# A change to a kernel

A Trainium2 kernel in Tile for eight cores. Each change is traced through the code before it is run; then its result is given, and at the end why.

## The inputs

From the reference program:

~~~python
D_MODEL = 1024
BATCH = 1
SEQ = 512
DEPTH = 2
HEAD_DIM = 64
NA_HEADS = 8
DIFF_HEADS = 4
GQA_Q_HEADS = 8
GQA_KV_HEADS = 2
BRANCH_WIDTH = 512
N_BRANCHES = 3
D_FF = 2816
GRID_W = 64
NA_WIN_ROWS = 8
NA_WIN_COLS = 16
WINDOW = 128
BLOCK = 128
T5_BUCKETS = 32
T5_MAX_DIST = 128
T5_HEADS = DIFF_HEADS + GQA_Q_HEADS
NEG_INF = -1e30
EPS = 1e-6
PROJ_SPLITS = (
    NA_HEADS * HEAD_DIM, NA_HEADS * HEAD_DIM, NA_HEADS * HEAD_DIM,
    DIFF_HEADS * 2 * HEAD_DIM, DIFF_HEADS * 2 * HEAD_DIM, DIFF_HEADS * 2 * HEAD_DIM,
    GQA_Q_HEADS * HEAD_DIM, GQA_KV_HEADS * HEAD_DIM, GQA_KV_HEADS * HEAD_DIM,
)
W_IN_COLS = sum(PROJ_SPLITS)
PROJ_OFFSETS = tuple(sum(PROJ_SPLITS[:i + 1]) for i in range(len(PROJ_SPLITS) - 1))
kernel_name = "hybrid_parallel_gated_encoder"
_drawn_inputs = setup_float32
def setup_float32(seed: int = 0) -> dict:
    key = jax.random.key(0)
    ks = jax.random.split(key, 16)
    def nrm(k, shape, scale):
        return jax.random.normal(k, shape, jnp.float32) * scale
    return {
        "x": nrm(ks[0], (BATCH, SEQ, D_MODEL), 1.0),
        "w_in": nrm(ks[1], (DEPTH, D_MODEL, W_IN_COLS), D_MODEL ** -0.5),
        "w_branch": nrm(ks[2], (DEPTH, N_BRANCHES, BRANCH_WIDTH, D_MODEL), BRANCH_WIDTH ** -0.5),
        "w_gate": nrm(ks[3], (DEPTH, D_MODEL, N_BRANCHES * D_MODEL), D_MODEL ** -0.5),
        "b_gate": nrm(ks[4], (DEPTH, N_BRANCHES * D_MODEL), 0.02),
        "w_o": nrm(ks[5], (DEPTH, D_MODEL, D_MODEL), D_MODEL ** -0.5),
        "norm_g": 1.0 + nrm(ks[6], (DEPTH, 3, D_MODEL), 0.02),
        "final_g": 1.0 + nrm(ks[7], (D_MODEL,), 0.02),
        "ffn_w_gate": nrm(ks[8], (DEPTH, 2, D_MODEL, D_FF), D_MODEL ** -0.5),
        "ffn_w_up": nrm(ks[9], (DEPTH, 2, D_MODEL, D_FF), D_MODEL ** -0.5),
        "ffn_w_down": nrm(ks[10], (DEPTH, 2, D_FF, D_MODEL), D_FF ** -0.5),
        "na_rpb": nrm(ks[11], (DEPTH, NA_HEADS, 2 * NA_WIN_ROWS - 1, 2 * NA_WIN_COLS - 1), 0.1),
        "diff_lambda": nrm(ks[12], (DEPTH, 4, HEAD_DIM), 0.1),
        "diff_subln_g": 1.0 + nrm(ks[13], (DEPTH, 2 * HEAD_DIM), 0.02),
        "gqa_sink": nrm(ks[14], (DEPTH, GQA_Q_HEADS), 0.5),
        "rel_bias_table": nrm(ks[15], (T5_BUCKETS, T5_HEADS), 0.1),
    }
def setup_float32(seed=0):
    import zlib
    import numpy as np
    out = dict(_drawn_inputs(seed))
    spreads = {}
    factors = {'b_gate': 8.0,
     'final_g': 2.855,
     'na_rpb': 6.242,
     'diff_lambda': 2.699,
     'diff_subln_g': 4.578,
     'gqa_sink': 8.0}
    for name, (base, spread) in spreads.items():
        noise = np.random.default_rng([zlib.crc32(name.encode()), seed]).standard_normal(out[name].shape)
        drawn = base * np.exp(spread * noise) if base else spread * noise
        out[name] = __import__('jax').numpy.asarray(drawn.astype(out[name].dtype))
    for name, factor in factors.items():
        out[name] = (out[name] * factor).astype(out[name].dtype)
    return out
def setup_inputs():
    return {k: jnp.asarray(v).astype(jnp.bfloat16) for k, v in setup_float32(0).items()}
~~~

## The kernel

This version passes the check below. Parts that the changes do not touch are left out, as marked.

~~~python
import math
import ml_dtypes
import numpy as np
from concourse import bass, mybir
BF = mybir.dt.bfloat16
F32 = mybir.dt.float32
ALU = mybir.AluOpType
ACT = mybir.ActivationFunctionType
GROUPS = [list(range(8))]
EPS = 1e-6
HT = 256
NEG = -1e30
# ... lines 13 to 47 left out
def kernel(tc, ins, outs):
# ... lines 49 to 65 left out
    ):
        def psum(dtype=F32, n=512):
            return pp.tile([128, n], dtype, tag="ps", name="ps")
        def bc_cols(ap, n):
            return ap.unsqueeze(1).broadcast_to([ap.shape[0], n, ap.shape[1]])
        xa = [sp.tile([128, 2, 1024], BF, tag=f"got{s}", bufs=1, name="xa") for s in range(2)]
        def load_x(s):
            for b in range(2):
                t0 = s * HT + b * 128
                sy.dma_start(out=xa[s][:, b, :], in_=ins["x"][0, t0 : t0 + 128, :])
# ... lines 76 to 85 left out
        def wdma(out, in_):
# ... lines 87 to 94 left out
            queue.append(i)
# ... lines 96 to 177 left out
            wgt[l] = g
        def load_out(l):
            a = wp.tile([128, 8, 128], BF, name=f"wac{l}")
            wdma(a[0:64], ins["w_branch"][l, 0].rearrange("(r p) m -> p r m", p=64))
            wdma(a[64:128], ins["w_branch"][l, 2].rearrange("(r p) m -> p r m", p=64))
            b_ = wp.tile([128, 4, 128], BF, name=f"wbb{l}")
            wdma(b_[:], ins["w_branch"][l, 1].rearrange("(r p) m -> p r m", p=128))
            o = wp.tile([128, 8, 128], BF, name=f"wo{l}")
            for k in range(0, 8, 4):
                wdma(
                    o[:, k : k + 4, :],
                    ins["w_o"][l][k * 128 : k * 128 + 512, :].rearrange("(r p) m -> p r m", p=128),
                )
            wac[l], wbb[l], wo[l] = a, b_, o
        ones = kp.tile([128, 128], BF, name="ones")
        v.memset(ones[:], 1.0)
        wake = sp.tile([128, 512], BF, tag="ptn", bufs=3, name="wake")
        v.memset(wake[:], 0.0)
        ps = psum()
        for _ in range(8):
            te.matmul(ps[:], lhsT=ones[:], rhs=wake[:], start=True, stop=True)
        inv = kp.tile([8, 1], BF, name="inv")
        v.memset(inv[:], 1.0 / 1024)
        onef = kp.tile([128, 8], F32, name="onef")
        v.memset(onef[:], 1.0)
        mhalf = kp.tile([128, 2], F32, name="mhalf")
        v.memset(mhalf[:], -0.5)
        scrap = kp.tile([128, 1], F32, name="scrap")
        def warm_table(func):
            sc.activation(scrap[:], mhalf[:, 0:1], func)
        warm_table(ACT.Silu)
        identf = kp.tile([128, 128], F32, name="identf")
        xres = [kp.tile([128, HT], F32, name=f"xres{s}") for s in range(2)]
        g32 = kp.tile([128, 7], F32, name="g32")
        hg32 = kp.tile([128, 7], F32, name="hg32")
        xgo = {}
        class Half:
# ... lines 215 to 221 stand in the diff
            te.transpose(ps[:, 0:7], graw[:], ident[0:7, 0:7])
            v.tensor_copy(g32[:], ps[:, 0:7])
            v.tensor_scalar(hg32[:], g32[:], 0.5, None, ALU.mult)
            pt = psum(BF, 1024)
            for b in range(4):
                te.transpose(pt[:, b * 128 : (b + 1) * 128], xin[:, b, :], ident[:])
            for s in range(2):
                sc.copy(xres[s][:], pt[:, s * HT : (s + 1) * HT])
                next_xg(s, 1)
        def next_xg(s, gi):
            t = sp.tile([128, HT], F32, tag=f"xgo{s}", bufs=1, name="xgo")
            v.tensor_scalar(t[:], xres[s][:], g32[:, gi : gi + 1], None, ALU.mult)
            xgo[s] = t
        gk = kp.tile([128, 8], F32, name="gk")
        def first_g():
            ps = psum(BF, 1024)
            te.transpose(ps[:, 0:8], grow[:], ident[0:8, 0:8])
            v.tensor_copy(gk[:], ps[:, 0:8])
        def first(s):
            o = Half()
            def turn_x():
                o.bank = [psum(BF, 1024) for _ in range(2)]
                for k in range(8):
                    for b in range(2):
                        c0 = (k % 4) * HT + b * 128
                        te.transpose(
                            o.bank[k // 4][:, c0 : c0 + 128], xa[s][:, b, k * 128 : (k + 1) * 128], ident[:]
                        )
            def scale_x():
                o.xg = sp.tile([128, 8, HT], BF, tag=f"xg{s}", bufs=1, name="xg")
                for k in range(8):
                    src = o.bank[k // 4][:, (k % 4) * HT : (k % 4 + 1) * HT]
                    if k in (0, 1, 2, 3, 7):
                        v.tensor_scalar(o.xg[:, k, :], src, gk[:, k : k + 1], None, ALU.mult)
                    else:
                        sc.activation(o.xg[:, k, :], src, ACT.Copy, scale=gk[:, k : k + 1])
            def sum_x(b):
                if b == 0:
                    o.ss = sp.tile([128, 2], F32, tag=f"rct{s}", bufs=1, name="ss")
                junk = sp.tile([128, 1024], BF, tag=f"yac{s}", bufs=1, name="junk")
                sc.activation(junk[:], xa[s][:, b, :], ACT.Square, scale=1.0 / 32, accum_out=o.ss[:, b : b + 1])
            def norm_x():
                t = sp.tile([128, 2], F32, tag=f"rcu{s}", bufs=1, name="rcu")
                gp.tensor_scalar(t[:], o.ss[:], EPS, None, ALU.add)
                o.rc = sp.tile([128, 2], F32, tag=f"rc{s}", name="rc")
                gp.tensor_tensor(o.rc[:], t[:], mhalf[:, 0:2], ALU.pow)
            def ssq():
                scale_x()
                sum_x(0)
            def last():
                sum_x(1)
                norm_x()
            o.red, o.ssq, o.last = turn_x, ssq, last
            o.sum_x, o.scale_x = sum_x, scale_x
            return o
        plan = [
            g.split()
            for g in (
                ["a0", "x0 a1"]
                + ["x1 y0", "m0 x0 y1", "m1 x1 a0", "x0 a1"]
                + ["x1 a0", "x0 a1"]
                + ["x1 y0", "m0 x0 y1", "m1 x1 a0", "f0 b0 b1 f1 f2"]
            )
        ]
        RING = 12
        FIN = ("xg0", "got1", "win")
        def landing(name):
            kind, s = name[0], int(name[1])
# ... lines 290 to 296 stand in the diff
            }[kind]
            pool = wp if tag == "win" else sp
# ... lines 299 to 304 stand in the diff
                self.dst = [(name, t) for name in names for t in landing(name)]
                self.block = tc.collective(
                    replica_groups=GROUPS,
                    shared_outs=[t[:] for _, t in self.dst],
                    sems=max(len(self.dst), 0 if opened else RING),
                    stream=f"g{stream}",
                )
                self.cc = self.block.__enter__()
                self.n = 0
        opened = []
        def open_next():
            if plan:
                opened.append(Group(plan.pop(0), len(plan) % 3))
        def send(name, src, mode="repeat", pattern="R p f -> S p R f"):
            m = opened[-1]
            (due, dst), sem = m.dst[m.n], m.cc.sems[m.n - len(m.dst)]
            assert due == name
            inc = m.cc.remote_dma_broadcast_einops(dst[:], src, remote_sem=sem, **{mode: pattern})
            m.cc.wait_inc(sem, inc, acquire=[dst[:]])
            m.n += 1
            if m.n == len(m.dst):
                m.block.__exit__(None, None, None)
                open_next()
            return dst
        def send_x(s, gi, o, src):
            msg = sp.tile([128, HT], BF, tag=f"msg{s}", bufs=1, name="msg")
            v.scalar_tensor_tensor(msg[:], src, hg32[:, gi : gi + 1], xgo[s][:], ALU.mult, ALU.add)
            o.xg = send(f"x{s}", msg[:])
        def add_term(s, gi, o, src):
            v.scalar_tensor_tensor(xres[s][:], src, 0.5, xres[s][:], ALU.mult, ALU.add)
            o.sq = sp.tile([128, HT], BF, tag=f"sq{s}", bufs=1, name="sq")
            sc.activation(o.sq[:], xres[s][:], ACT.Square)
            o.later = lambda: next_xg(s, gi + 1)
        def send_q(s, o):
            ps = psum()
            te.matmul(ps[:, 0:HT], lhsT=ones[:], rhs=o.sq[:], start=True, stop=True)
            row = sp.tile([1, HT], BF, tag=f"row{s}", bufs=1, name="row")
            sc.copy(row[:], ps[0:1, 0:HT])
            o.sg = send(f"x{s}", row[:], pattern="R p f -> S (R p) f")
        def rcol(s, o):
# ... lines 345 to 347 left out
            ps = psum()
# ... lines 349 to 353 left out
            v.tensor_scalar(t[:], ps[:, 0:2], EPS, None, ALU.add)
# ... lines 355 to 362 left out
        def rbc(s, dg):
            ps = psum()
# ... lines 365 to 369 left out
        def reduce_mm(got):
            ps = psum()
            for r_ in range(8):
                te.matmul(ps[:, 0:HT], lhsT=ident[:], rhs=got[:, r_, :], start=r_ == 0, stop=r_ == 7)
            return ps
        def ffn_half(s, l, i, inp, pend, first_=False, last=False, during_down=None):
            w, d = wgu[l, i], wd[l, i]
            banks, gus, sis, acts = {}, {}, {}, {}
            def up(j, e):
                if e == 0:
                    banks[j] = psum()
# ... lines 381 to 388 left out
            def up_rest():
                banks[2] = psum()
# ... lines 391 to 410 left out
            def turn_rest(t):
                pt = psum(BF, 1024)
                for b in range(2):
                    te.transpose(pt[0:96, b * 128 : (b + 1) * 128], t[b][:], ident[:])
                a = sp.tile([128, HT], BF, tag=f"act{s}2", bufs=1, name="act")
                sc.copy(a[0:96], pt[0:96, 0:HT])
                acts[2] = a
            def gu(j):
                t = sp.tile([128, 2, HT], BF, tag=f"gu{s}", bufs=2, name="gu")
                v.tensor_tensor(t[:], banks[j][:].rearrange("p (e t) -> p e t", e=2), bc_cols(r[:], 2), ALU.mult)
                si = sp.tile([128, HT], BF, tag=f"si{s}", bufs=2, name="si")
                sc.activation(si[:], t[:, 0, :], ACT.Silu)
                gus[j], sis[j] = t, si
            def fin(j):
                a = sp.tile([128, HT], BF, tag=f"act{s}{j}", bufs=1, name="act")
                v.tensor_tensor(a[:], sis[j][:], gus[j][:, 1, :], ALU.mult)
                acts[j] = a
            if first_:
                up(0, 0)
                up(0, 1)
                up_rest()
                rc = rcol(s, inp)
                dg = rdiag(s, rc)
                tr = act_rest(rc)
            else:
                up_rest()
                rc = rcol(s, inp)
                up(0, 0)
                dg = rdiag(s, rc)
                tr = act_rest(rc)
                if pend:
                    pend.early()
                up(0, 1)
            late = pend is not None and pend.late
            now = None if late else pend
            if now:
                now.pre()
            r = rbc(s, dg)
# ... lines 449 to 462 stand in the diff
            if last:
                fin(1)
            if now:
# ... lines 466 to 471 stand in the diff
                    for e in range(2):
                        c0 = (2 * q + e) * 128
                        te.matmul(
                            db[q][:, e * HT : (e + 1) * HT],
                            lhsT=d[0 : MS[j], j, c0 : c0 + 128],
                            rhs=acts[j][0 : MS[j], :],
                            start=j == 2 and e == 0,
                            stop=j == 1,
                            skip_group_check=True,
                        )
                    if j == 0 and q == 1:
                        fin(1)
                        if now:
# ... lines 485 to 496 stand in the diff
                if q == 3:
                    v.tensor_copy(dst[:, 0:HT], db[q][:, 0:HT])
                    sc.copy(dst[:, HT:512], db[q][:, HT:512])
                elif q == 1:
                    v.tensor_copy(dst, db[q][:])
                else:
                    sc.copy(dst, db[q][:])
            got = send(f"a{s}", part[:], "rearrange", "R p S f -> S p R f")
            if late:
                pend.later()
            return got
        def last_down(d, acts):
            gots = []
            for b in range(2):
                db = [psum(), psum()]
                for j in (2, 0, 1):
                    for m in range(8):
                        te.matmul(
                            db[m // 4][:, (m % 4) * 128 : (m % 4 + 1) * 128],
                            lhsT=d[0 : MS[j], j, m * 128 : m * 128 + 128],
                            rhs=acts[j][0 : MS[j], b * 128 : (b + 1) * 128],
                            start=j == 2 and m % 4 == 0,
                            stop=j == 1,
                            skip_group_check=True,
                        )
                part = sp.tile([128, 8, 128], BF, tag=f"part{b}", bufs=1, name="partb")
                sc.copy(part[:, 0:4, :].rearrange("p e t -> p (e t)"), db[0][:])
                v.tensor_copy(part[:, 4:8, :].rearrange("p e t -> p (e t)"), db[1][:])
                gots.append(send(f"b{b}", part[:], "rearrange", "R p S f -> S p R f"))
            return gots
        def own_turned():
            t = sp.tile([128, 4, 128], F32, tag="sx", bufs=4, name="xt")
            ps = psum()
            for b in range(4):
                te.transpose(
                    ps[:, b * 128 : (b + 1) * 128], xres[b // 2][:, (b % 2) * 128 : (b % 2 + 1) * 128], identf[:]
# ... lines 533 to 535 left out
        def final_tail(xt, blocks, got, ch):
            o, n = Half(), len(blocks)
            def red():
                o.ps = psum()
                for b in range(n):
                    for r_ in range(8):
                        te.matmul(
                            o.ps[:, b * 128 : (b + 1) * 128],
                            lhsT=got[:, r_, b * 128 : (b + 1) * 128],
                            rhs=ident[:],
                            start=r_ == 0,
                            stop=r_ == 7,
                        )
            def upd():
                y = sp.tile([128, n, 128], F32, tag="gr", bufs=3, name="y")
                for b, t in enumerate(blocks):
                    v.scalar_tensor_tensor(
                        y[:, b, :], o.ps[:, b * 128 : (b + 1) * 128], 0.5, xt[:, t, :], ALU.mult, ALU.add
                    )
                o.msg_ = sp.tile([128, n * 65], F32, tag=f"ymsg{ch % 2}", bufs=1, name="ymsg")
                v.tensor_tensor(
                    o.msg_[:, 0 : n * 64].bitcast(BF).rearrange("p (b f) -> p b f", b=n), y[:], bc_cols(gfr[:], n), ALU.mult
                )
                ss = o.msg_[:, n * 64 :]
                for b in range(n):
                    junk = sp.tile([128, 128], BF, tag="dsq", name="junk")
                    sc.activation(junk[:], y[:, b, :], ACT.Square, scale=1.0 / 32, accum_out=ss[:, b : b + 1])
                o.out = send(f"f{ch}", o.msg_[:])
            def norm():
                t = sp.tile([128, n], F32, tag=f"rcu{ch}", bufs=1, name="rf")
                ss = o.out[:, :, n * 64 :]
                for b in range(n):
                    junk = sp.tile([128, 8], F32, tag="jk8", bufs=2, name="junk")
                    v.tensor_tensor_reduce(
                        out=junk[:], in0=ss[:, :, b], in1=onef[:], scale=1.0, scalar=EPS,
                        op0=ALU.mult, op1=ALU.add, accum_out=t[:, b : b + 1],
                    )
                o.rc = sp.tile([128, n], F32, tag=f"rc{ch}", name="rf3")
                gp.tensor_tensor(o.rc[:], t[:], mhalf[:, 0:n], ALU.pow)
            def store():
                rc = o.rc
                for b, tb in enumerate(blocks):
                    res = sp.tile([128, 8, 128], BF, tag=("yac0", "yac1", "kk", "vt")[tb], bufs=1, name="res")
                    src = o.out[:, :, b * 64 : (b + 1) * 64].bitcast(BF)
                    v.tensor_scalar(res[:, 0:6, :], src[:, 0:6, :], rc[:, b : b + 1], None, ALU.mult)
                    sc.activation(res[:, 6:8, :], src[:, 6:8, :], ACT.Copy, scale=rc[:, b : b + 1])
                    sy.dma_start(
                        out=outs[0][0, tb * 128 : tb * 128 + 128, :], in_=res[:].rearrange("p r f -> p (r f)")
                    )
            o.red, o.later, o.store = red, upd, store
            o.norm = norm
            return o
        def tail(s, gi, mm, got=None):
            o = Half()
            def pre():
                if got is None:
# ... lines 592 to 599 stand in the diff
            def red():
                if got is None:
                    o.ps = mm()
            def msg():
                send_x(s, gi, o, o.ps[:, 0:HT])
            def upd():
# ... lines 606 to 612 stand in the diff
        def t5_vectors():
            for which, scr in ((0, scr_d), (1, scr_g)):
                vec = sp.tile([128, 1024], BF, tag=f"md{which}", bufs=1, name="vec")
                tb = tabs[:, which : which + 1].broadcast_to([33, 128])
                for hf in range(2):
                    ps = psum()
                    te.matmul(ps[:], lhsT=tb, rhs=onehot[:, hf * 512 : (hf + 1) * 512], start=True, stop=True)
                    sc.activation(vec[:, hf * 512 : (hf + 1) * 512], ps[:], ACT.Copy, scale=8.0)
                sy.dma_start(out=scr[0 : 128 * 1024].rearrange("(p j) -> p j", j=1024), in_=vec[:])
        def t5_load():
            nonlocal bdt, bgt
            bdt = kp.tile([128, 768], BF, name="bdt")
            sy.dma_start(
                out=bdt[:],
                in_=scr_d[127 : 127 + 128 * 1023].rearrange("(p j) -> p j", j=1023)[
                    :, bass.ds(((pid + 1) % 2) * 128, 768)
                ],
            )
            bgt = kp.tile([128, 384], BF, name="bgt")
            sy.dma_start(
                out=bgt[:], in_=scr_g[383 : 383 + 128 * 1023].rearrange("(p j) -> p j", j=1023)[:, 0:384]
            )
        def na_store(l):
            sy.dma_start(
                out=scr_n[l][:].rearrange("(r j) -> r j", j=465),
                in_=ins["na_rpb"][l, 0].rearrange("a b -> (a b)").unsqueeze(0).broadcast_to([REP, 465]),
            )
        def na_load(l):
            raw = sp.tile([128, 528], BF, tag=f"nraw{l}", bufs=1, name="nraw")
            for up in range(2):
                base = 480 - 31 * up
                sy.dma_start(
                    out=raw[64 * up : 64 * up + 64, 0:498],
                    in_=scr_n[l][base : base + 64 * 929].rearrange("(p j) -> p j", j=929)[:, 0:498],
                )
            nraw[l] = raw
        def na_end(l):
            nb = kp.tile([128, 15, 64], BF, name=f"nb{l}")
            for c0 in (0, 31, 62):
                n = min(31, 64 - c0)
                win_ = nraw[l][:, c0 : c0 + 465].rearrange("p (a b) -> p a b", b=31)[:, :, 0:n]
                v.scalar_tensor_tensor(
                    nb[:, :, c0 : c0 + n], win_, 8.0, bc_cols(namask[:, c0 : c0 + n], 15), ALU.mult, ALU.add
                )
            nab[l] = nb
        def scalars(l):
# ... lines 659 to 661 left out
            v.tensor_reduce(sm[:], pr[:], mybir.AxisListType.X, ALU.add)
# ... lines 663 to 670 left out
            ns = kp.tile([128, 1], F32, name=f"nsink{l}")
            v.tensor_scalar(ns[:], sinkr[:, l : l + 1], -1.0, None, ALU.mult)
            nsink[l] = ns
        def lambdas():
            for l in range(2):
# ... lines 676 to 679 left out
                v.scalar_tensor_tensor(nl[:], ex[:, 1:2], -lam_init, ex[:, 0:1], ALU.add, ALU.subtract)
                neglam[l] = nl
        lamsm = {}
        sx_g = [kp.tile([128, 400], F32, name=f"sxg{t}") for t in range(4)]
        def score_tile(name):
            return sp.tile([128, 512], F32, tag="sx", bufs=4, name=name)
        def ttr(ps, bias, init, out_s):
            nm = sp.tile([128, 1], F32, tag="nm", bufs=16, name="nm")
            v.tensor_tensor_reduce(
                out=out_s, in0=ps, in1=bias, scale=-0.125, scalar=init, op0=ALU.add, op1=ALU.min, accum_out=nm[:]
            )
            return nm
        def expo(out_s, n, nm, tag):
            p = sp.tile([128, 512], BF, tag="p" + tag, bufs=3, name="p")
            den = sp.tile([128, 1], F32, tag="den", bufs=12, name="den")
            sc.activation(p[:, 0:n], out_s[:, 0:n], ACT.Exp, bias=nm[:], scale=-1.0, accum_out=den[:])
            return p, den
        def diag(den, extra=None):
            ri = sp.tile([128, 1], F32, tag="ri", bufs=12, name="ri")
            v.reciprocal(ri[:], den[:])
            dg = sp.tile([128, 128], BF, tag="dg", bufs=8, name="dg")
            if extra is None:
                v.tensor_scalar(dg[:], ident[:], ri[:], None, ALU.mult)
            else:
                v.tensor_scalar(dg[:], ident[:], ri[:], extra, ALU.mult, ALU.mult)
            return dg
        def turn(p, dg, nb_, tag, eng=None):
            pt = psum()
# ... lines 708 to 718 left out
        def attention(l, inp, pend, next_gi):
# ... lines 720 to 734 left out
            def proj_k(s, half):
                if half == 0:
                    b2s[s] = psum()
# ... lines 738 to 742 left out
            def proj_q(s, half):
                if half == 0:
                    b1s[s] = psum()
# ... lines 746 to 760 left out
            def pick_qd(s, q):
# ... lines 762 to 764 left out
                v.scalar_tensor_tensor(qs[s][:], q[:, 0, 128:256], par[:, 1:2], q0[:], ALU.mult, ALU.add)
            def values_mm(s, b):
                bv = psum()
# ... lines 768 to 782 left out
            def gate(s, b, part=None):
                if part in (None, 0):
                    gbank[s, b] = psum()
                ps = gbank[s, b]
                for k in range(8) if part is None else range(4 * part, 4 * part + 4):
# ... lines 788 to 798 left out
            def s_diff(out, s, c, k0, k1):
                one(out, qs[s][64 * c : 64 * c + 64, :], kd[64 * c : 64 * c + 64, k0:k1])
            def s_na(out, t, k0, k1):
                one(out, qa[t // 2][0:64, (t % 2) * 128 : (t % 2) * 128 + 128], kac[0:64, k0:k1])
            def s_gqa(out, t, k0, k1):
                one(out, qa[t // 2][64:128, (t % 2) * 128 : (t % 2) * 128 + 128], kac[64:128, k0:k1])
            def b_diff(s, k0, k1):
                return bdt[:, 256 - 256 * s + k0 : 256 - 256 * s + k1]
            def b_na(t, k0, k1):
                st = 7 - 2 * t + k0 // 64
                return nab[l][:, st : st + (k1 - k0) // 64, :].rearrange("p a b -> p (a b)")
            def b_gqa(t, k0, k1):
                o = 128 * (1 - t)
                return bgt[:, o + k0 : o + k1]
            GK = ((0, 256), (0, 384), (128, 512), (256, 512))
            BIG = 1e30
            def turn_diff(e0, g0, e1_, g1, eng=None):
                pt = psum()
# ... lines 817 to 820 left out
                            lhsT=p[:, kt * 128 : (kt + 1) * 128],
                            rhs=dg[:],
                            start=c == 0,
                            stop=c == 1,
                        )
                ab = sp.tile([128, 512], BF, tag="ptd", bufs=2, name="ptd")
                (eng or sc.copy)(ab[:], pt[:])
                return ab
            def pv_diff(ab):
                po = psum()
                for kt in range(4):
                    te.matmul(
                        po[:, 0:128],
                        lhsT=ab[:, kt * 128 : (kt + 1) * 128],
                        rhs=vt[:, kt, 64:192],
                        start=kt == 0,
                        stop=kt == 3,
                    )
                return po
            def sub_norm(po):
                sq = sp.tile([128, 128], BF, tag="dsq", name="dsq")
                ss = sp.tile([128, 1], F32, tag="dss", name="dss")
                ob = sp.tile([128, 128], BF, tag="dob", name="dob")
                sc.copy(ob[:], po[:, 0:128])
                v.tensor_tensor_reduce(
                    out=sq[:], in0=po[:, 0:128], in1=ob[:], scale=1.0 / 128, scalar=EPS,
                    op0=ALU.mult, op1=ALU.add, accum_out=ss[:],
                )
                rd = sp.tile([128, 1], F32, tag="drd", name="drd")
                gp.tensor_tensor(rd[:], ss[:], mhalf[:, 0:1], ALU.pow)
                return ob, rd
            def sub_dd(rd):
                dd = sp.tile([128, 128], BF, tag="ddg", name="ddg")
                v.tensor_scalar(dd[:], ident[:], rd[:], None, ALU.mult)
                return dd
            def sub_out(s, ob, dd):
                pq = psum()
# ... lines 858 to 864 stand in the diff
                    te.matmul(
                        py[r0 : r0 + 64, b * 128 : (b + 1) * 128],
                        lhsT=vt[:, k0 + kt, c0 : c0 + 64],
                        rhs=pb[:, kt * 128 : (kt + 1) * 128],
                        start=kt == 0,
                        stop=kt == nb_ - 1,
                    )
            ymsg = {}
# ... lines 873 to 879 stand in the diff
                        pa[:, 0:HT], lhsT=wac[l][0:64, r_, :], rhs=yac[0:64, r_, 0:HT], start=r_ == 0, stop=r_ == 7
                    )
                    te.matmul(
                        pc[:, 0:HT], lhsT=wac[l][64:128, r_, :], rhs=yac[64:128, r_, 0:HT], start=r_ == 0, stop=r_ == 7
                    )
                for h in range(4):
# ... lines 886 to 892 stand in the diff
                return pa, pc, pb_
            def merge(s, br):
                ms = []
                for b, ps in zip((0, 2, 1), br):
# ... lines 897 to 903 stand in the diff
            def out_mm(md):
                ps = psum()
                for r_ in range(8):
                    te.matmul(ps[:, 0:HT], lhsT=wo[l][:, r_, :], rhs=md[:, r_, :], start=r_ == 0, stop=r_ == 7)
                return ps
            proj_k(0, 0)
            proj_k(0, 1)
            dg = rdiag(0, rcs[0])
# ... lines 912 to 917 stand in the diff
            pend.upd()
            keep_k(0)
            for b in range(2):
                values_out(0, b, values_mm(0, b))
            q_ = keep_q(0)
            pick_qd(0, q_)
            for t in range(4):
                n = GK[t][1] - GK[t][0]
                v.tensor_copy(sx_g[t][:, n : n + 1], nsink[l][:])
# ... lines 927 to 949 stand in the diff
            gate(0, 1, 0)
            rs[1] = rbc(1, dg)
            tg0 = turn(eg0[0], gg0, 2, "g")
            gate_out(0, 0)
            keep_k(1)
            bv = values_mm(1, 0)
            l1, l2, l3 = psum(), psum(), psum()
            s_diff(l1[:, 0:256], 0, 0, 256, 512)
            s_diff(l2[:, 0:256], 0, 1, 256, 512)
            s_na(l1[:, 256:512], 0, 256, 512)
            s_gqa(l2[:, 256:384], 1, 256, 384)
            s_na(l3[:, 0:256], 1, 256, 512)
            values_out(1, 0, bv)
            nd0 = ttr(l1[:, 0:256], b_diff(0, 256, 512), nd0[:], xd[0][:, 256:512])
            ed0 = expo(xd[0], 512, nd0, "d")
            nd1 = ttr(l2[:, 0:256], b_diff(0, 256, 512), nd1[:], xd[1][:, 256:512])
            ed1 = expo(xd[1], 512, nd1, "d")
            nn0 = ttr(l1[:, 256:512], b_na(0, 256, 512), nn0[:], xn[0][:, 256:512])
            en0 = expo(xn[0], 512, nn0, "n")
            nn1 = ttr(l3[:, 0:256], b_na(1, 256, 512), nn1[:], xn[1][:, 256:512])
            en1 = expo(xn[1], 512, nn1, "n")
            ng1 = ttr(l2[:, 256:384], b_gqa(1, 256, 384), ng1[:], sx_g[1][:, 256:384])
            eg1 = expo(sx_g[1], 385, ng1, "g")
            bv = values_mm(1, 1)
            proj_q(1, 0)
            proj_q(1, 1)
            gd0 = diag(ed0[1])
            gd1 = diag(ed1[1], neglam[l][:])
            gn0 = diag(en0[1])
            values_out(1, 1, bv, True)
            td = turn_diff(ed0, gd0, ed1, gd1, v.tensor_copy)
            gate(0, 1, 1)
            tn0 = turn(en0[0], gn0, 4, "n")
            gn1 = diag(en1[1])
            gg1 = diag(eg1[1])
            pod = pv_diff(td)
            ob, rd = sub_norm(pod)
            tn1 = turn(en1[0], gn1, 4, "n", v.tensor_copy)
            tg1 = turn(eg1[0], gg1, 3, "g")
# ... lines 989 to 991 left out
            py = psum()
            pv(py, 1, 0, tg0, 0, 2)
            pv(py, 0, 0, tn0, 0, 4)
            pv(py, 0, 1, tn1, 0, 4)
            pv(py, 1, 1, tg1, 0, 3)
            y_send(0, py)
            sub_out(0, ob, dd)
            yac0 = sub_send(0)
            pick_qd(1, q_)
            xd = [score_tile("sxd") for _ in range(2)]
            xn = [score_tile("sxn") for _ in range(2)]
            ps_d, ps_n, ps_g = [None, None], [psum(), psum()], [psum(), psum()]
            s_na(ps_n[0][:], 2, 0, 512)
            s_gqa(ps_g[0][:, 0:384], 2, 128, 512)
            gate(0, 2, 1)
            for c in range(2):
                ps_d[c] = psum()
                s_diff(ps_d[c][:], 1, c, 0, 512)
            s_na(ps_n[1][:], 3, 0, 512)
            s_gqa(ps_g[1][:, 0:256], 3, 256, 512)
            nn0 = ttr(ps_n[0][:], b_na(2, 0, 512), BIG, xn[0][:])
            en0 = expo(xn[0], 512, nn0, "n")
            nd0 = ttr(ps_d[0][:], b_diff(1, 0, 512), BIG, xd[0][:])
            ed0 = expo(xd[0], 512, nd0, "d")
            gate_out(0, 1)
            nd1 = ttr(ps_d[1][:], b_diff(1, 0, 512), BIG, xd[1][:])
            ed1 = expo(xd[1], 512, nd1, "d")
            gate_out(0, 2)
            gate(1, 0)
            gd0 = diag(ed0[1])
            nn1 = ttr(ps_n[1][:], b_na(3, 0, 512), BIG, xn[1][:])
            en1 = expo(xn[1], 512, nn1, "n")
            gd1 = diag(ed1[1], neglam[l][:])
            br = branch_mm(0, yac0)
            td = turn_diff(ed0, gd0, ed1, gd1)
            md0 = merge(0, br)
            gn0 = diag(en0[1])
            gn1 = diag(en1[1])
            ng0 = ttr(ps_g[0][:, 0:384], b_gqa(2, 128, 512), nsink[l][:], sx_g[2][:, 0:384])
# ... lines 1031 to 1051 stand in the diff
            pv(py, 1, 0, tg0, 1, 3)
            pv(py, 1, 1, tg1, 2, 2)
            y_send(1, py)
            sub_out(1, ob, dd)
            gate(1, 2, 0)
            t0.ssq()
            gate(1, 2, 1)
            yac1 = sub_send(1)
            t0.later()
            gate_out(1, 0)
            gate_out(1, 1)
            gate_out(1, 2)
            warm_table(ACT.Silu)
            t1 = tail(1, next_gi, lambda: out_mm(t1.md))
            t1.late = True
            def early():
                t1.md = merge(1, branch_mm(1, yac1))
            t1.early = early
            return [t0, t1]
        def ffn(l, i, cur, pend, gi, between=None, during_down=None, early=None):
            got = ffn_half(0, l, i, cur[0], pend, first_=l == 0 and i == 0)
            ta = tail(0, gi, None, got)
            if between:
                between()
            if early:
                ta.early = early
            got_b = ffn_half(1, l, i, cur[1], ta, during_down=during_down)
            return [ta, tail(1, gi, None, got_b)]
        def second():
            cur[1].last()
            own_x()
        first_g()
        cur = [first(0), first(1)]
        cur[0].sum_x(0)
        cur[0].red()
        cur[0].scale_x()
        cur[0].last()
# ... lines 1089 to 1095 left out
        cur = ffn(0, 0, cur, cur[1], 1, second, lambda: na_end(0), lambda: (t5_vectors(), t5_load()))
# ... lines 1097 to 1117 left out
        got = ffn_half(0, 1, 1, cur[0], cur[1])
        xt = own_turned()
        fa = final_tail(xt, (0, 1), got, 0)
        gots = ffn_half(1, 1, 1, cur[1], fa, last=True)
        def spin(n):
            ps = psum()
# ... lines 1124 to 1128 left out
        fb[0].red()
        fb[0].later()
        fa.norm()
        spin(3)
        fb[1].red()
        fb[1].later()
# ... lines 1135 to 1139 left out
~~~

## The check

Each version is built for the chip and then run in the instruction-level simulator with its race detector on. The run must end, and the outputs must be finite and agree with the reference within bounds. A version can fail by a data race, a semaphore race, a deadlock, NaN or inf, wrong values, a read of memory that it has not written, or a refusal by the build. The simulator fills memory that was never written with NaN and refuses most reads of bytes that still belong to an earlier tile. Tile gives a tile its slot at its first write; tiles of one tag take their slots in the order in which the code first writes them, while other ready work may be reordered; a deadlock over slots is found when the kernel is built.

## Change 1, to the kernel above

~~~diff
--- before.py
+++ after.py
@@ -215,7 +215,7 @@
             late = False
             def nothing(self):
                 pass
-            early = pre = msg = upd = ssq = later = nothing
+            early = pre = mid = end = msg = upd = ssq = later = nothing
         def own_x():
             v.tensor_copy(identf[:], ident[:])
             ps = psum(BF, 1024)
@@ -290,7 +290,7 @@
             shape, tag, dt = {
                 "x": ([128, 8, HT], f"xg{s}", BF),
                 "a": ([128, 8, HT], f"got{s}", BF),
-                "y": ([128, 8, HT + 128], f"yac{s}", BF),
+                "y": ([128, 8, HT], f"yac{s}", BF),
                 "m": ([128, 8, HT], f"md{s}", BF),
                 "b": ([128, 8, 128], f"md{s}", BF),
                 "f": ([128, 8, 65 if s else 130], FIN[s % 3], F32),
@@ -299,6 +299,8 @@
             t = [pool.tile(shape, dt, tag=tag, bufs=1, name=kind + "in")]
             if kind == "x":
                 t.append(sp.tile([8, HT], BF, tag=f"sg{s}", bufs=1, name="sg"))
+            elif kind == "y":
+                t.append(sp.tile([128, 8, 128], BF, tag=f"ydf{s}", bufs=1, name="ydf"))
             return t
         class Group:
             def __init__(self, names, stream):
@@ -449,14 +451,17 @@
             up(1, 0)
             turn_rest(tr)
             gu(0)
+            if now:
+                now.mid()
             if now and not last:
                 now.red()
             up(1, 1)
             if last:
                 now.red()
+            fin(0)
             if now:
+                now.end()
                 now.msg()
-            fin(0)
             if now:
                 now.upd()
             gu(1)
@@ -466,6 +471,10 @@
                 now.later()
             if last:
                 return last_down(d, acts)
+            if late:
+                pend.red()
+                pend.msg()
+                pend.upd()
             db = [psum() for _ in range(4)]
             for j in (2, 0, 1):
                 for q in range(4):
@@ -485,12 +494,8 @@
                             now.ssq()
                         if during_down:
                             during_down()
-                if j == 2 and late:
-                    pend.red()
-                    pend.msg()
-                    pend.upd()
-            if late:
-                pend.ssq()
+                if j == 0 and late:
+                    pend.ssq()
             part = sp.tile([128, 8, HT], BF, tag=f"part{s}", bufs=1, name="part")
             for q in range(4):
                 dst = part[:, 2 * q : 2 * q + 2, :].rearrange("p e t -> p (e t)")
@@ -592,8 +597,18 @@
                     return
                 t4 = sp.tile([128, 4, HT], BF, tag=f"yac{s}", bufs=1, name="t4")
                 v.tensor_tensor(t4[:], got[:, 0:4, :], got[:, 4:8, :], ALU.add)
+                o.t4 = t4
+            def mid():
+                if got is None:
+                    return
+                t4 = o.t4
                 t2 = sp.tile([128, 2, HT], F32, tag="gr2", bufs=1, name="t2")
                 v.tensor_tensor(t2[:], t4[:, 0:2, :], t4[:, 2:4, :], ALU.add)
+                o.t2 = t2
+            def end():
+                if got is None:
+                    return
+                t2 = o.t2
                 t1 = sp.tile([128, HT], F32, tag="ptd", bufs=2, name="t1")
                 v.tensor_tensor(t1[:], t2[:, 0, :], t2[:, 1, :], ALU.add)
                 o.ps = t1
@@ -606,7 +621,7 @@
                 add_term(s, gi, o, o.ps[:, 0:HT])
             def ssq():
                 send_q(s, o)
-            o.pre, o.red, o.msg, o.upd, o.ssq = pre, red, msg, upd, ssq
+            o.pre, o.mid, o.end, o.red, o.msg, o.upd, o.ssq = pre, mid, end, red, msg, upd, ssq
             return o
         nab, bdt, bgt, neglam, subs, hb, nsink, ebs, nraw = {}, None, None, {}, {}, {}, {}, {}, {}
         bdt = None
@@ -858,7 +873,7 @@
                 te.matmul(pq[:, 0:128], lhsT=ob[:], rhs=dd[:], start=True, stop=True)
                 v.tensor_scalar(ymsg[s][:, HT:], pq[:, 0:128], subs[l][:], None, ALU.mult)
             def sub_send(s):
-                return send(f"y{s}", ymsg[s][:])
+                return send(f"y{s}", ymsg[s][:, 0:HT]), send(f"y{s}", ymsg[s][:, HT:])
             def pv(py, half, b, pb, k0, nb_):
                 r0, c0 = (0, 0) if half == 0 else (64, 192)
                 for kt in range(nb_):
@@ -873,7 +888,8 @@
             def y_send(s, py):
                 ymsg[s] = sp.tile([128, HT + 128], BF, tag=f"ymsg{s}", bufs=1, name="ymsg")
                 sc.copy(ymsg[s][:, 0:HT], py[:, 0:HT])
-            def branch_mm(s, yac):
+            def branch_mm(s, ys):
+                yac, ydf = ys
                 pa, pc, pb_ = psum(), psum(), psum()
                 for r_ in range(8):
                     te.matmul(
@@ -886,7 +902,7 @@
                     te.matmul(
                         pb_[:, 0:HT].rearrange("p (a b) -> p a b", a=2),
                         lhsT=wbb[l][:, h, :],
-                        rhs=yac[:, 2 * h : 2 * h + 2, HT:],
+                        rhs=ydf[:, 2 * h : 2 * h + 2, :],
                         start=h == 0,
                         stop=h == 3,
                     )
@@ -897,7 +913,8 @@
                     m_ = sp.tile([128, HT], BF, tag=f"m{b}", name="m")
                     v.scalar_tensor_tensor(m_[:], tg[s, b][:], 1.0, ps[:, 0:HT], ALU.add, ALU.mult)
                     ms.append(m_)
-                v.tensor_tensor(ms[0][:], ms[0][:], ms[1][:], ALU.add)
+                    if b == 2:
+                        v.tensor_tensor(ms[0][:], ms[0][:], ms[1][:], ALU.add)
                 mm = sp.tile([128, HT], BF, tag=f"mm{s}", bufs=1, name="mm")
                 v.tensor_tensor(mm[:], ms[0][:], ms[2][:], ALU.add)
                 return send(f"m{s}", mm[:])
@@ -912,6 +929,8 @@
             proj_q(0, 0)
             proj_q(0, 1)
             pend.pre()
+            pend.mid()
+            pend.end()
             rs[0] = rbc(0, dg)
             pend.red()
             pend.msg()
@@ -927,23 +946,23 @@
             gate(0, 0, 0)
             pend.ssq()
             gate(0, 0, 1)
-            e1, e2, e3, e4 = psum(), psum(), psum(), psum()
-            s_gqa(e2[:, 256:512], 0, 0, 256)
-            s_diff(e1[:, 0:256], 0, 0, 0, 256)
-            s_diff(e2[:, 0:256], 0, 1, 0, 256)
+            e1, e2, e3 = psum(), psum(), psum()
+            s_gqa(e1[:, 0:256], 0, 0, 256)
             s_na(e1[:, 256:512], 0, 0, 256)
-            s_gqa(e4[:, 0:256], 1, 0, 256)
-            s_na(e3[:, 0:256], 1, 0, 256)
+            s_gqa(e2[:, 0:256], 1, 0, 256)
+            s_na(e2[:, 256:512], 1, 0, 256)
+            s_diff(e3[:, 0:256], 0, 0, 0, 256)
+            s_diff(e3[:, 256:512], 0, 1, 0, 256)
             xd = [score_tile("sxd") for _ in range(2)]
             xn = [score_tile("sxn") for _ in range(2)]
-            ng0 = ttr(e2[:, 256:512], b_gqa(0, 0, 256), nsink[l][:], sx_g[0][:, 0:256])
-            nd0 = ttr(e1[:, 0:256], b_diff(0, 0, 256), BIG, xd[0][:, 0:256])
-            nd1 = ttr(e2[:, 0:256], b_diff(0, 0, 256), BIG, xd[1][:, 0:256])
+            ng0 = ttr(e1[:, 0:256], b_gqa(0, 0, 256), nsink[l][:], sx_g[0][:, 0:256])
+            nd0 = ttr(e3[:, 0:256], b_diff(0, 0, 256), BIG, xd[0][:, 0:256])
+            nd1 = ttr(e3[:, 256:512], b_diff(0, 0, 256), BIG, xd[1][:, 0:256])
             eg0 = expo(sx_g[0], 257, ng0, "g")
             proj_k(1, 0)
             nn0 = ttr(e1[:, 256:512], b_na(0, 0, 256), BIG, xn[0][:, 0:256])
-            nn1 = ttr(e3[:, 0:256], b_na(1, 0, 256), BIG, xn[1][:, 0:256])
-            ng1 = ttr(e4[:, 0:256], b_gqa(1, 0, 256), nsink[l][:], sx_g[1][:, 0:256])
+            nn1 = ttr(e2[:, 256:512], b_na(1, 0, 256), BIG, xn[1][:, 0:256])
+            ng1 = ttr(e2[:, 0:256], b_gqa(1, 0, 256), nsink[l][:], sx_g[1][:, 0:256])
             dg = rdiag(1, rcs[1])
             gg0 = diag(eg0[1])
             proj_k(1, 1)
@@ -1031,21 +1050,21 @@
             eg0 = expo(sx_g[2], 385, ng0, "g")
             gate(1, 1)
             ng1 = ttr(ps_g[1][:, 0:256], b_gqa(3, 256, 512), nsink[l][:], sx_g[3][:, 0:256])
-            eg1 = expo(sx_g[3], 257, ng1, "g")
             tn0 = turn(en0[0], gn0, 4, "n")
             pod = pv_diff(td)
             tn1 = turn(en1[0], gn1, 4, "n", v.tensor_copy)
+            gg0 = diag(eg0[1])
             ob, rd = sub_norm(pod)
-            pend.later()
-            gg0 = diag(eg0[1])
+            eg1 = expo(sx_g[3], 257, ng1, "g")
             gg1 = diag(eg1[1])
             t0 = tail(0, next_gi, lambda: out_mm(md0))
             t0.red()
             tg0 = turn(eg0[0], gg0, 3, "g")
             tg1 = turn(eg1[0], gg1, 2, "g")
+            t0.msg()
             dd = sub_dd(rd)
-            t0.msg()
             t0.upd()
+            pend.later()
             py = psum()
             pv(py, 0, 0, tn0, 0, 4)
             pv(py, 0, 1, tn1, 0, 4)
~~~

### Trace

1. The hunks, in order.
   - `Half` gains no-op attributes `mid` and `end`.
   - Landing "y" shrinks to [128, 8, 256] under tag `yac{s}`, and a second landing `ydf` [128, 8, 128] appears under tag `ydf{s}`.
   - `ffn_half` gains `now.mid()` and `now.end()`, and `fin(0)` moves before `now.msg()`. The late `red/msg/upd` move ahead of `db`, and the late `ssq` goes after j == 0.
   - `tail.pre` splits into `pre`, `mid` and `end` (tiles t4, t2, t1; tags `yac{s}`, `gr2`, `ptd`).
   - `sub_send` sends twice, and `branch_mm` takes a pair.
   - `merge` does its first add inside the loop.
   - Attention calls `mid` and `end` after `pre`.
   - The first score block goes from four PSUM banks (e1 to e4) to three, with a new assignment of products to banks.
   - Later in attention, `eg1`, `gg0`, `t0.msg` and `pend.later` change places.

2. `Half` attributes: does every `now` own `mid` and `end`? `first(s)` and `final_tail` return `Half()`, whose class now binds both to `nothing`. `tail` sets its own. This closes.

3. Landing y: do the bytes and the send order agree?
   - The old row is 8*384*2 = 6144 bytes. The new ones are 8*256*2 = 4096 and 8*128*2 = 2048, so the sum is unchanged.
   - The other `yac{s}` users (`t4`, `junk`, `res`) need 2048 bytes each.
   - `sub_send` sends `ymsg[s][:, 0:HT]` (256 columns) into the [128, 8, 256] tile, then `ymsg[s][:, HT:]` (128 columns) into `ydf`. `landing` returns them in that order, and both are named `y{s}`, so `assert due == name` holds.
   - `ymsg` is written in 0:256 by `y_send` and in 256:384 by `sub_out`, and both precede `sub_send`.

4. Semaphores: group "m0 x0 y1" now has 1+2+2 = 5 destinations, and "x1 y0" has 4. The index `m.n - len(m.dst)` runs -5 to -1, and `sems=max(5, 0)` requests 5. The last group "f0 b0 b1 f1 f2" already requests 5. Each send waits on its own entry through `wait_inc`. No two sends of a group share an index.

5. Send order under the moved calls.
   - In the late case `early` sends m1, then `pend.msg` sends x1, `pend.ssq` (after j = 0) sends the second x1, and `part` sends a0. That is "m1 x1 a0".
   - In attention, `merge(0, br)` sends m0, `t0.msg` sends x0, `t0.ssq` sends the second x0, and `sub_send(1)` sends y1 twice. That matches "m0 x0 y1".

6. `pre`, `mid` and `end`: can t4 lose its slot before `mid` reads it?
   - Between `pre` and `mid` stand `rbc`, `up(1, 0)`, `turn_rest` and `gu(0)`. The printed parts of these write no `yac` tile.
   - For half 0, the y0 landing belongs to the group opened after a1, which is later in the code than `end`. For half 1, the y1 landing group opens after the y0 sends, also later.
   - t1 exists before `send_x` reads `o.ps`, since `now.end()` precedes `now.msg()`. In attention `end` precedes `msg` as well. This closes.

7. Late tail and PSUM slots: `pend.red()` runs `out_mm`, one bank, before the four `db` banks. Its readers `msg` and `upd` also stand before `db`. `send_q` after j = 0 takes a fifth bank while the four `db` banks are held; before the change it also ran before their evacuation. `o.sq` is written by `upd`, so `ssq` has its input. The pool's depth is in left-out lines, but the count of live banks at that point does not rise.

8. `fin(0)` earlier: `sis[0]` and `gus[0]` come from `gu(0)`, which stands above it. `gu` has two slots and `gu(1)` comes later. This closes.

9. `merge`: the loop order is b = 0, 2, 1. At b == 2, `ms` holds two entries, so the same sum is formed, and `ms[2]` exists at the final add.

10. `branch_mm`: `ydf[:, 2 * h : 2 * h + 2, :]` is [128, 2, 128], matching the output view with a=2. h = 0 takes cores 0 and 1, and h = 3 takes 6 and 7.

11. First score block. Which array rows does each product use?
    - `s_na` reads `qa[...][0:64]` and `kac[0:64]`: contraction partitions 0 to 63, row tile 0.
    - `s_gqa` reads `[64:128]` of both: row tile 64.
    - `s_diff` with c = 0 reads partitions 0 to 63, with c = 1 partitions 64 to 127.

    Before the change:
    - e1 held `s_diff` c = 0 and `s_na`, both row tile 0.
    - e2 held `s_gqa` and `s_diff` c = 1, both row tile 64.
    - e3 held only `s_na`, and e4 only `s_gqa`.

    Each bank was therefore written from one row tile.

12. After the change:
    - `s_gqa(e1[:, 0:256], ...)` is row tile 64, and the next line `s_na(e1[:, 256:512], ...)` is row tile 0.
    - `s_gqa(e2[:, 0:256])` and `s_na(e2[:, 256:512])` repeat the pair.
    - `s_diff(e3[:, 0:256], 0, 0, ...)` is row tile 0, and `s_diff(e3[:, 256:512], 0, 1, ...)` is row tile 64.

    A tile of 512 fp32 columns is one 2 KiB bank, so each pair targets one bank, over all 128 output partitions.

13. Does anything keep the two writes of a pair apart? In the Trainium skill, PSUM — Partial Sum Buffer states that different row tiles may not access one PSUM bank at the same time, that software must synchronize them, and that two such writes of one tiling mode to one bank and quadrant raise the collision error. Disjoint columns do not help, since the bank is one RAM. The Trainium skill's TensorE: Matmul & The Clock Gate says that matmuls of different row groups run concurrently, starting about 4 ns apart. Here each streams 256 columns, about 107 ns at the warm clock, so the overlap is nearly whole. Both writes are on the TensorE queue, where Tile gives queue order only, which does not suffice across row tiles. No printed instruction between the lines makes the second wait for the first. The body of `one` is left out; its operand slices fix the rows.

14. Does the rest of the kernel keep that split? l1 takes `s_diff` c = 0 and `s_na` (rows 0 to 63), l2 takes `s_diff` c = 1 and `s_gqa` (rows 64 to 127), and l3 takes `s_na`. `branch_mm` puts the 0:64 and 64:128 products in `pa` and `pc`. Only the new e1, e2 and e3 mix row tiles.

15. Remaining moves: the `ttr` readers name the new columns correctly (ng0 from e1 0:256, nn0 from e1 256:512, ng1 from e2 0:256, nn1 from e2 256:512, nd0 and nd1 from e3). `gg0` follows `eg0`, and `gg1` follows the moved `eg1`. `pend.later` writes `xgo[1]`, which `t1.msg` reads later in the next `ffn_half`.

16. Weighing: the sends, slots, shapes and values hold. The fault is the pair of unsynchronized TensorE writes from row tiles 0 and 64 into one bank, three times in each attention call and first in layer 0. The forecast is a PSUM bank conflict reported as a data race, ahead of any comparison of values.

Verdict before the run: it fails with a data race (chance of passing: 9 in 100).

### Result

The version failed with a data race.

~~~text
concourse.bass_interp.WorkerRaceCondition: Worker process crashed during simulation: 1 (exit code 1), 2 (exit code 1), 3 (exit code 1), 4 (exit code 1), 5 (exit code 1), 6 (exit code 1), 7 (exit code 1), 8 (exit code 1)
Worker 1 raised bass_rust.PsumBankConflict: PSUM bank conflict (core 0): PE WRITE(ps_790) and the earlier PE WRITE(ps_790) both use PSUM bank 6, partitions 0-31, and nothing orders them: the earlier instruction is PE instruction #524 and engine PE is only synchronized with PE instructions through #472. PSUM collision: two Tensor Engine matmuls from different row tiles (stationary operands at SBUF partitions 64 and 0, tiling mode 64x128) write the same PSUM bank quadrant (partitions 0-127 and 0-127) without ordering. The PE array runs different row tiles of one tiling mode concurrently; on trn2 [cut]
Prior Instruction I-793 :  PE Matmult out=[dt.float32@ps_790_set:[[512, 128], [1, 256]]] in=[dt.bfloat16@kk_681_set+66048:[[1024, 64], [1, 256]], dt.bfloat16@q_765_set+33024:[[512, 64], [1, 128]]] start_tensor_calc=True stop_tensor_calc=True tile_size=(64, 128) tile_position=(64, 0) ldweights=False  layer=timed_kernel
Current Instruction I-794 :  PE Matmult out=[dt.float32@ps_790_set+256:[[512, 128], [1, 256]]] in=[dt.bfloat16@kk_681_set+512:[[1024, 64], [1, 256]], dt.bfloat16@q_765_set+256:[[512, 64], [1, 128]]] start_tensor_calc=True stop_tensor_calc=True tile_size=(64, 128) tile_position=(0, 0) ldweights=False  update:S[PE_88]+=6 layer=timed_kernel
Prior Instruction Traceback:
File "kernel.py", line 1127, in kernel
cur = attention(l, cur, cur[1], 3 * l + 2)
File "kernel.py", line 950, in attention
s_gqa(e1[:, 0:256], 0, 0, 256)
File "kernel.py", line 819, in s_gqa
one(out, qa[t // 2][64:128, (t % 2) * 128 : (t % 2) * 128 + 128], kac[64:128, k0:k1])
~~~

## Trying a fix

Steps 11 to 13 found it: I-793 is `s_gqa` at row 64, I-794 `s_na` at row 0, both in ps_790 (`e1`), bank 6; #524 is unsynchronized. `e2` and `e3` repeat it. Three 256-column products per row tile need two banks each, so four in all.

~~~diff
--- before.py
+++ after.py
@@ -947,21 +947,21 @@
             pend.ssq()
             gate(0, 0, 1)
-            e1, e2, e3 = psum(), psum(), psum()
+            e1, e2, e3, e4 = psum(), psum(), psum(), psum()
             s_gqa(e1[:, 0:256], 0, 0, 256)
-            s_na(e1[:, 256:512], 0, 0, 256)
-            s_gqa(e2[:, 0:256], 1, 0, 256)
+            s_na(e2[:, 0:256], 0, 0, 256)
+            s_gqa(e1[:, 256:512], 1, 0, 256)
             s_na(e2[:, 256:512], 1, 0, 256)
             s_diff(e3[:, 0:256], 0, 0, 0, 256)
-            s_diff(e3[:, 256:512], 0, 1, 0, 256)
+            s_diff(e4[:, 0:256], 0, 1, 0, 256)
             xd = [score_tile("sxd") for _ in range(2)]
             xn = [score_tile("sxn") for _ in range(2)]
             ng0 = ttr(e1[:, 0:256], b_gqa(0, 0, 256), nsink[l][:], sx_g[0][:, 0:256])
             nd0 = ttr(e3[:, 0:256], b_diff(0, 0, 256), BIG, xd[0][:, 0:256])
-            nd1 = ttr(e3[:, 256:512], b_diff(0, 0, 256), BIG, xd[1][:, 0:256])
+            nd1 = ttr(e4[:, 0:256], b_diff(0, 0, 256), BIG, xd[1][:, 0:256])
             eg0 = expo(sx_g[0], 257, ng0, "g")
             proj_k(1, 0)
-            nn0 = ttr(e1[:, 256:512], b_na(0, 0, 256), BIG, xn[0][:, 0:256])
+            nn0 = ttr(e2[:, 0:256], b_na(0, 0, 256), BIG, xn[0][:, 0:256])
             nn1 = ttr(e2[:, 256:512], b_na(1, 0, 256), BIG, xn[1][:, 0:256])
-            ng1 = ttr(e2[:, 0:256], b_gqa(1, 0, 256), nsink[l][:], sx_g[1][:, 0:256])
+            ng1 = ttr(e1[:, 256:512], b_gqa(1, 0, 256), nsink[l][:], sx_g[1][:, 0:256])
             dg = rdiag(1, rcs[1])
             gg0 = diag(eg0[1])
~~~

`e1` is now written only from row 64, `e2` and `e3` only from row 0, and `e4` only from row 64; every reader follows its product. The new order of products stays. Four banks is the count that passed before the change, so a slot deadlock is unlikely. What remains is a second fault in the split sends or the moved late tail, which the first stop could have hidden; the trace closed those, so a pass is likely. Chance of passing: 84 in 100.

The patched version passed the check.

The run confirms that one row tile per bank clears the conflict, with the change's new order of products kept; no run tested its other hunks alone, and the patched version was not run on a chip. The patch cures the fault: no bank of this block takes two row tiles any more. It gives up the change's saving of one PSUM bank. No other printed place mixes row tiles in a bank.

## Why change 1 failed

The deciding rule is in the Trainium skill's PSUM page: two row tiles of one tiling mode may not write one bank and quadrant unordered, whatever the columns. Before the change, each of the four banks took a single row tile, so queue order was enough. The hazard is real on a chip: the page reports error 1004 measured for such writes at 4 or more columns. This kernel on a chip: not run.

The trace in hindsight. One sentence is false, though nothing turns on it: step 4 says that each send waits through `wait_inc`, but that call only declares the coming count, and this core's later reads and writes of the landing tile wait for it. Step 12 decided it, and step 13 supplied the rule. Step 13 left the body of `one` open; the message settles it with its tile positions and its 128 output partitions. Step 7 could not see the pool's depth and rested on the count of live banks, which does not rise. The patched version passes with the send, slot and tail changes of steps 3 to 10 untouched, so the check raised nothing against them.

To carry over. When a change regroups matmul products into fewer PSUM banks, write down each product's stationary start partition beside its bank, and check that no quadrant of a bank receives unordered writes from two different row tiles of one tiling mode, even at disjoint columns.
